# A change to a kernel

A Trainium2 kernel in Tile. Each change is traced through the code before it is run; then its result is given, and at the end why.

## The inputs

From the reference program:

~~~python
D_MODEL = 1024
BATCH = 1
SEQ = 256
DEPTH = 2
GRID_W = 64
CTX_LEN = 256
EPS = 1e-6
DEEPNORM_ALPHA = (2 * DEPTH) ** 0.25
DEEPNORM_BETA = (8 * DEPTH) ** -0.25
RET_HEADS = 8
RET_DK = 64
RET_DV = 128
RET_CHUNK = 128
RET_W = RET_HEADS * RET_DV
ATT_HEADS = 16
ATT_KV_HEADS = 4
ATT_DH = 64
ATT_W = ATT_HEADS * ATT_DH
Q_BLOCK = 128
ROPE_THETA = 10000.0
CONV_CH = 1024
CONV_K = 31
N_EXPERTS = 64
TOP_K = 8
N_GROUPS = 8
TOPK_GROUPS = 4
D_EXPERT = 256
D_SHARED = 256
ROUTED_SCALE = 2.5
MOE_BLOCK = 128
N_BRANCHES = 3
SPLIT_SIZES = (RET_HEADS * RET_DK, RET_HEADS * RET_DK, RET_W, RET_W,
               ATT_W, ATT_KV_HEADS * ATT_DH, ATT_KV_HEADS * ATT_DH,
               2 * CONV_CH, N_BRANCHES * D_MODEL)
D_IN = sum(SPLIT_SIZES)
kernel_name = 'hybrid_dit_retention_gqa_conformer_moe'
~~~

The reference program's inputs, by name, type and shape:

~~~text
x: float32 [1, 256, 1024]
c: float32 [1, 1024]
ctx: float32 [1, 256, 1024]
c_ctx: float32 [1024]
w_ada: float32 [2, 1024, 6144]
b_ada: float32 [2, 6144]
w_in: float32 [2, 1024, 9728]
ret_decay_logit: float32 [2, 2, 8]
att_q_norm: float32 [2, 64]
att_k_norm: float32 [2, 64]
conv_dw: float32 [2, 31, 1024]
conv_db: float32 [2, 1024]
conv_ln_g: float32 [2, 1024]
conv_ln_b: float32 [2, 1024]
w_ret_o: float32 [2, 1024, 1024]
w_att_o: float32 [2, 1024, 1024]
w_conv_o: float32 [2, 1024, 1024]
w_out: float32 [2, 1024, 1024]
ln1_g: float32 [2, 1024]
ln1_b: float32 [2, 1024]
w_router: float32 [2, 1024, 64]
router_bias: float32 [2, 64]
w_exp_gate: float32 [2, 64, 1024, 256]
w_exp_up: float32 [2, 64, 1024, 256]
w_exp_down: float32 [2, 64, 256, 1024]
w_sh_gate: float32 [2, 1024, 256]
w_sh_up: float32 [2, 1024, 256]
w_sh_down: float32 [2, 256, 1024]
ln2_g: float32 [2, 1024]
ln2_b: float32 [2, 1024]
~~~

## The kernel

This version passes the check below. Parts that the changes do not touch are left out, as marked.

~~~python
import numpy as np
from contextlib import ExitStack, contextmanager, nullcontext
import concourse.bass as bass
import concourse.tile as tile
from concourse import mybir
from concourse.bass import ds
F32 = mybir.dt.float32
FR = mybir.dt.float32r
BF = mybir.dt.bfloat16
I32 = mybir.dt.int32
AF = mybir.ActivationFunctionType
OP = mybir.AluOpType
AX = mybir.AxisListType
PSUM = bass.MemoryType.PSUM
DRAM = bass.MemoryType.DRAM
D = 1024
T = 256
L = 2
EPS = 1e-6
ALPHA = (2 * L) ** 0.25
NE = 64
BIG = 3.0e38
CAPS = {0: [240, 204, 168, 164, 160, 152, 148, 144, 140, 128, 124, 120, 120, 116, 112, 112, 108, 104, 100, 100, 92, 92, 88,
            88, 88, 88, 80, 76, 64, 64, 64, 64, 64, 64, 64, 64, 64, 64, 60, 60, 56, 56, 56, 48, 48, 48, 48, 48, 44, 44,
            44, 44, 40, 40, 36, 36, 36, 32, 32, 32, 28, 28, 28, 20],
        1: [144, 124, 112, 108, 104, 100, 88, 88, 84, 80, 76, 76, 64, 64, 64, 60, 60, 56, 52, 52, 52, 48, 44, 44, 40, 40, 40,
            40, 40, 40, 36, 36, 36, 36, 36, 32, 32, 32, 28, 28, 28, 28, 28, 24, 24, 24, 24, 20, 20, 20, 20, 20, 20, 16,
            16, 16, 16, 16, 16, 12, 12, 12, 12, 8]}
def blocks(cap):
    return [cap] if cap <= 128 else [128, cap - 128]
_C = {}
_off = 0
for _n, _w in (("ident", 128), ("upper", 128), ("iota", 256), ("iota64", 128), ("tok", 4),
               ("eid", 1), ("caps0", 64), ("caps1", 64), ("cos", 64), ("sin", 64),
               ("delta", 512), ("sel", 2), ("dummy", 2)):
    _C[_n] = (_off, _w)
    _off += _w
NCONST = _off
S_RQ, S_RK, S_RV, S_RG, S_AQ, S_AK, S_AV, S_CU, S_GT = 0, 2, 4, 8, 12, 16, 17, 18, 26
def body(ctx, tc, A, out, dbg=None):
    nc = tc.nc
    pe, act, dve, pool, sp = nc.tensor, nc.scalar, nc.vector, nc.gpsimd, nc.sync
    def mkpool(name, bufs, space=None):
        kw = {} if space is None else {"space": space}
        return ctx.enter_context(tc.tile_pool(name=name, bufs=bufs, **kw))
    consts = mkpool("consts", 1)
    wk = mkpool("work", 2)
    ps = mkpool("psum", 1, PSUM)
    dr = mkpool("dram", 1, DRAM)
    def dump(name, ap):
        if dbg is not None and name in dbg:
            sp.dma_start(dbg[name], ap)
    cst = consts.tile([128, NCONST], F32, name="cst")
    sp.dma_start(cst, A["consts"])
    def C(n, p=128):
        o, w = _C[n]
        return cst[:p, o:o + w]
    ident = C("ident")
    ones = consts.tile([128, 128], F32, name="ones")
    dve.memset(ones, 1.0)
    mean_d = consts.tile([128, 128], F32, name="mean_d")
    dve.memset(mean_d, 1.0 / D)
    mean_e = consts.tile([128, 128], F32, name="mean_e")
    dve.memset(mean_e, 1.0 / 128)
    ones_b = consts.tile([128, 128], BF, name="ones_b")
    dve.memset(ones_b, 1.0)
    upper_b = consts.tile([128, 128], BF, name="upper_b")
    dve.tensor_copy(upper_b, C("upper"))
    eps = consts.tile([128, 1], F32, name="eps")
    dve.memset(eps, EPS)
    cosT = C("cos").rearrange("p (t f) -> p t f", t=2)
    sinT = C("sin").rearrange("p (t f) -> p t f", t=2)
    nchunk = [0]
    def hilo(hi, lo, src, eng=dve):
        act.activation(hi, src, AF.Copy)
        eng.tensor_tensor(lo, src, hi, op=OP.subtract)
    last_dma = [None]
    W = {}
    @contextmanager
    def weight_pool(name, raw, parts, share=0):
        with tc.tile_pool(name=name, bufs=1) as p:
            W.update(pool=p, raw=raw, parts=parts, share=share)
            yield
    def chunk(ap, nk):
        p = W["pool"]
        w = p.tile([128, 2048], F32, name="raw", tag="raw", bufs=W["raw"])
        last_dma[0] = sp.dma_start(w, ap)
        r = []
        for j in range(2):
            hi = p.tile([128, 1024], FR, name="whi", tag="whi", bufs=W["parts"])
            lo = p.tile([128, 1024], FR, name="wlo", tag="wlo", bufs=W["parts"])
            nchunk[0] += 1
            hilo(hi, lo, w[:, j * 1024:j * 1024 + 1024], pool if W["share"] and nchunk[0] % W["share"] == 0 else dve)
            r.append(tuple(z.rearrange("p (k n) -> p k n", k=nk) for z in (hi, lo)))
        return r
    def slab(ap):
        return chunk(ap, 4)
    def bank(tag="mm", bufs=4):
        return ps.tile([128, 512], F32, name=tag, tag=tag, bufs=bufs)
    def mm(o, a, b, start, stop):
        ops = []
        for x, y in zip(a, b):
            ops += [(x[0], y[0]), (x[0], y[1])]
            if len(x) == 2:
                ops.append((x[1], y[0]))
        for i, (l_, r_) in enumerate(ops):
            pe.matmul(o, l_, r_, start=start and i == 0, stop=stop and i == len(ops) - 1)
    def rsqrt(o, var, n):
        act.activation(o, var, AF.Ln, bias=eps[:o.shape[0]], scale=n)
        act.activation(o, o, AF.Exp, scale=-0.5)
    cv = consts.tile([128, 8, 2], F32, name="cv")
    sp.dma_start(cv, A["cond"].rearrange("p (k n) -> p k n", k=8))
    act.activation(cv, cv, AF.Silu)
    cond = consts.tile([128, 8, 4], FR, name="condr")
    hilo(cond[:, :, 0:2], cond[:, :, 2:4], cv)
    modrow = dr.tile([L, 2, 6 * D], F32, name="modrow")
    modT = consts.tile([128, L, 2, 8, 2], F32, name="modT")
    def ada(l, c0, c1):
        for j in range(c0, c1):
            p = bank()
            for h, w in enumerate(slab(A["w_ada"][l * 24 + j])):
                mm(p[:4, :256], [(cond[:, 4 * h + k],) for k in range(4)], [(w[0][:, k], w[1][:, k]) for k in range(4)],
                   h == 0, h == 1)
            r = wk.tile([5, 256], F32, name="adarow", tag="adarow")
            sp.dma_start(r[4:5], A["b_ada"][l:l + 1, j * 256:j * 256 + 256])
            act.activation(r[0:4], p[:4, :256], AF.Copy)
            m = j // 4
            if m < 2:
                q = bank("aux", 2)
                for i in range(2):
                    pe.matmul(q[:, 2 * i:2 * i + 2], r[:, i * 128:i * 128 + 128], C("sel", 5), start=True, stop=True)
                k0 = 2 * (j % 4)
                dve.tensor_scalar(modT[:, l, m, k0:k0 + 2], q[:, :4].rearrange("p (a b) -> p a b", a=2),
                                  float(m), None, op0=OP.add)
            else:
                q = bank("aux", 2)
                pe.matmul(q[:2, :256], C("sel", 5), r, start=True, stop=True)
                s = wk.tile([2, 256], F32, name="adasum", tag="adasum")
                dve.tensor_scalar(s, q[:2, :256], 1.0 if m == 4 else 0.0, None, op0=OP.add)
                sp.dma_start(modrow[l, :, j * 256:j * 256 + 256], s)
    def bcast(P, ap, name, tag=None):
        t = P.tile([128, D], F32, name=name, tag=tag or name, bufs=1)
        sp.dma_start(t, ap.to_broadcast([128, D]))
        return t
    def mod_b(P, l, m, who):
        return bcast(P, modrow[l, who:who + 1, m * D:(m + 1) * D], f"mod{m}{who}", f"mod{m}{who if m == 2 or m == 5 else 0}")
    lg = consts.tile([128, L * 16], F32, name="lg")
    sp.dma_start(lg, A["decay"].to_broadcast([128, L * 16]))
    e_, s_, s2, t_ = (consts.tile([128, L * 16], F32, name=n) for n in ("e_", "s_", "s2", "t_"))
    act.activation(t_, lg, AF.Abs)
    act.activation(e_, t_, AF.Exp, scale=-1.0)
    dve.tensor_scalar(s_, e_, 2.0, None, op0=OP.add)
    dve.reciprocal(s_, s_)
# ... lines 154 to 159 left out
    dve.tensor_tensor(t_, t_, s_, op=OP.mult)
    dve.tensor_scalar(lg, lg, 0.0, None, op0=OP.min)
    dve.scalar_tensor_tensor(lg, t_, -2.0, lg, op0=OP.mult, op1=OP.add)
    lgx = consts.tile([128, 3, L * 8], F32, name="lgx")
# ... lines 164 to 168 left out
    h2d = dr.tile([512, D], F32, name="h2d")
    yd = dr.tile([512 + 256, D], F32, name="yd")
    xd = dr.tile([512, D], F32, name="xd")
    x1d = dr.tile([512, D], F32, name="x1d")
    def actt(name):
        return wk.tile([128, 512], F32, name=name, tag="act", bufs=3)
    def pool_of(name):
        return tc.tile_pool(name=name, bufs=1)
    def modulate(l, rows):
        hT = []
        for k in range(8):
            p = bank("tr", 2)
            for t in range(4):
                pe.transpose(p[:, t * 128:t * 128 + 128], rows[t][:, k * 128:k * 128 + 128], ident)
            h_ = actt("h_")
            for w in range(2):
                dve.tensor_scalar(h_[:, w * T:w * T + T], p[:, w * T:w * T + T], modT[:, l, 1, k, w:w + 1],
                                  modT[:, l, 0, k, w:w + 1], op0=OP.mult, op1=OP.add)
            hi = wk.tile([128, 512], FR, name="hh", tag="hT", bufs=16)
            lo = wk.tile([128, 512], FR, name="hl", tag="hT", bufs=16)
            hilo(hi, lo, h_)
            hT.append((hi, lo))
        return hT
    def row(name):
        return wk.tile([128, D], F32, name=name, tag="row", bufs=4)
    h4 = lambda z: z.rearrange("p a (h e) -> p a h e", e=64)
    def rope(P, o, src):
        nh = src.shape[2]
        c_ = cosT[:, :, None, :].to_broadcast([128, 2, nh, 32])
        s__ = sinT[:, :, None, :].to_broadcast([128, 2, nh, 32])
        x1, x2 = src[:, :, :, 0:32], src[:, :, :, 32:64]
        for o_, y1, y2, op in ((o[:, :, :, 0:32], c_, s__, OP.subtract), (o[:, :, :, 32:64], s__, c_, OP.add)):
            tmp = P.tile([128, 2, nh, 32], F32, name="rtmp", tag="rtmp", bufs=2)
            dve.tensor_tensor(o_, x1, y1, op=OP.mult)
            dve.tensor_tensor(tmp, x2, y2, op=OP.mult)
            dve.tensor_tensor(o_, o_, tmp, op=op)
    def mix(l, hT):
        NQ = 512 if l == 0 else T
        NT = NQ // 128
        NS = NQ // T
        B2 = 1 if l == 0 else 2
        x_src = A["tokens"] if l == 0 else xd
        def wi(s):
            return slab(A["w_in"][l * 38 + s])
        def wo(i, s):
            return slab(A["w_o"][(l * 4 + i) * 4 + s])
        def projT(w, n):
            o = [bank(), bank()]
            for h in range(2):
                for c in range(2):
                    mm(o[c][:, :n], [tuple(z[:, k, c * 128:c * 128 + 128] for z in w[h]) for k in range(4)],
                       [tuple(z[:, :n] for z in hT[4 * h + k]) for k in range(4)], h == 0, h == 1)
            return o
        def proj(w, src, nt):
            o = [bank().rearrange("p (a b) -> p a b", a=2) for _ in range(nt // 2)]
            for t in range(nt):
                for h in range(2):
                    mm(o[t // 2][:, t % 2], [tuple(z[:, t * 128:t * 128 + 128] for z in src[4 * h + k]) for k in range(4)],
                       [tuple(z[:, k] for z in w[h]) for k in range(4)], h == 0, h == 1)
            return o
        merged = []
        with pool_of(f"mix{l}") as M:
            def newT():
                return [tuple(M.tile([128, NQ], FR, name="bT", tag="bT", bufs=16) for _ in range(2)) for _ in range(8)]
            def merge(br, bT):
                for s in range(4):
                    gate = projT(wi(S_GT + br * 4 + s), NQ)
                    sg = []
                    for i in range(2):
                        sg.append(actt("sg")[:, :NQ])
                        act.activation(sg[i], gate[i][:, :NQ], AF.Sigmoid)
                    w = wo(br, s)
                    b = [bank(), bank()]
                    for h in range(2):
                        for c in range(2):
                            mm(b[c][:, :NQ], [tuple(z[:, k, c * 128:c * 128 + 128] for z in w[h]) for k in range(4)],
                               [bT[4 * h + k] for k in range(4)], h == 0, h == 1)
                    for i in range(2):
                        if len(merged) < 8:
                            if i == 0:
                                mg = row("mg")
                            m = mg[:, i * NQ:i * NQ + NQ]
                            dve.tensor_tensor(m, b[i][:, :NQ], sg[i], op=OP.mult)
                            merged.append(m)
                        else:
                            m = merged[2 * s + i]
                            dve.tensor_tensor(sg[i], b[i][:, :NQ], sg[i], op=OP.mult)
# ... lines 256 to 284 left out
    def norm(x_, gb, bb):
        st = wk.tile([128, 2, 6], F32, name="bst", tag="bst")
        mv = wk.tile([128, 4], F32, name="mv", tag="mv")
        for i in range(2):
            dve.bn_stats(st[:, i], x_[:, i * 512:i * 512 + 512])
        dve.bn_aggr(mv[:, 0:2], st)
        rsqrt(mv[:, 2:3], mv[:, 1:2], 1.0)
        dve.scalar_tensor_tensor(mv[:, 3:4], mv[:, 0:1], -1.0, mv[:, 2:3], op0=OP.mult, op1=OP.mult)
        act.activation(x_, x_, AF.Identity, bias=mv[:, 3:4], scale=mv[:, 2:3])
        dve.tensor_tensor(x_, x_, gb, op=OP.mult)
        pool.tensor_tensor(x_, x_, bb, op=OP.add)
    def conv(l, P, NQ, NS, proj_t, newT):
        cpk = P.tile([128, 8, 34], F32, name="cpk")
# ... lines 298 to 300 left out
        ys = []
        for t in range(8):
# ... lines 303 to 305 left out
            G = P.tile([128, NS, T + 30], F32, name="G", tag="G", bufs=2)
# ... lines 307 to 309 left out
            y = P.tile([128, NQ], F32, name="cy", tag="cy", bufs=8)
# ... lines 311 to 329 left out
    def retention(l, P, NQ, NS, NT, B2, proj_r, proj_t, newT):
        bT = newT()
        delta = C("delta").rearrange("p (j i) -> p j i", j=2)
        def two(name, dt=F32):
            return P.tile([128, 2, T], dt, name=name, tag=name, bufs=B2)
# ... lines 335 to 350 left out
        for half in range(2):
            qT, kT = [], []
            for s0, nt, dst in ((S_RQ, NT, qT), (S_RK, 4, kT)):
                bs = proj_r(s0 + half, nt)
                z = P.tile([128, 4, 256], F32, name="z", tag="z", bufs=B2)
# ... lines 356 to 358 left out
                for pr in range(2):
# ... lines 360 to 362 left out
                    hi = P.tile([128, nt * 128], FR, name="rqk", tag=f"rqk{s0}", bufs=4)
                    lo = P.tile([128, nt * 128], FR, name="rqk", tag=f"rqk{s0}", bufs=4)
                    hilo(hi[:, :nt * 128], lo[:, :nt * 128], p[:, :nt * 128])
                    dst.append((hi, lo))
            for pr in range(2):
                vb = proj_r(S_RV + half * 2 + pr, 4)
                vh = P.tile([128, 4, 256], FR, name="vh", tag="vh", bufs=B2)
                vl = P.tile([128, 4, 256], FR, name="vl", tag="vl", bufs=B2)
# ... lines 371 to 374 left out
                for hh in range(2):
                    rgs.append(P.tile([128, NQ], F32, name="rg", tag="rg", bufs=2))
                    act.activation(rgs[hh], gt[hh][:, :NQ], AF.Silu)
                for hh in range(2):
# ... lines 379 to 398 left out
                    y = P.tile([128, NQ], F32, name="ry", tag="ry", bufs=B2)
# ... lines 400 to 413 left out
    def attention(l, P, NQ, NS, NT, B2, proj_r, newT):
        nrm = P.tile([128, 2, 64], F32, name="nrm")
        sp.dma_start(nrm.rearrange("p a e -> p (a e)"), A["qk_norm"][l:l + 1].to_broadcast([128, 128]))
        def rms(o, b, which):
            sq = actt("sq").rearrange("p (a h e) -> p a h e", a=2, h=4)
            act.activation(sq, b, AF.Square)
            ss = P.tile([128, 2, 4], F32, name="ss", tag="ss", bufs=2)
            dve.tensor_reduce(ss, sq, axis=AX.X, op=OP.add)
            rsqrt(ss, ss, 1.0 / 64)
            dve.tensor_tensor(o, b, ss[:, :, :, None].to_broadcast([128, 2, 4, 64]), op=OP.mult)
            dve.tensor_tensor(o, o, nrm[:, which, None, None, :].to_broadcast([128, 2, 4, 64]), op=OP.mult)
        def heads(s, nt, which):
            bs = proj_r(s, nt)
            z = P.tile([128, 4, 256], F32, name="z", tag="z", bufs=B2)
            zn = P.tile([128, 2, 256], F32, name="zn", tag="zn", bufs=B2)
            rms(h4(zn), h4(bs[0]), which)
            rope(P, h4(z[:, 0:2]), h4(zn))
            if nt == 4:
                rms(h4(z[:, 2:4]), h4(bs[1]), which)
            return z
        def turned(z, pr, nt, n, tag, bufs):
            p = bank("tr", 2)
            for t in range(nt):
                pe.transpose(p[:, t * 128:t * 128 + 128], z[:, t, pr * 128:pr * 128 + 128], ident)
            hi = P.tile([128, n], FR, name=tag, tag=tag, bufs=bufs)
            lo = P.tile([128, n], FR, name=tag, tag=tag, bufs=bufs)
            hilo(hi, lo, p[:, :n])
            return hi, lo
# ... lines 442 to 444 left out
        vh = P.tile([128, 4, 256], FR, name="avh")
        vl = P.tile([128, 4, 256], FR, name="avl")
# ... lines 447 to 449 left out
        for s in range(4):
            z = heads(S_AQ + s, NT, 0)
            g = s // 2
            for pr in range(2):
                qh, ql = turned(z, pr, NT, NQ, "aqT", 4)
                dst = bT[2 * s + pr]
                for w in range(NS):
# ... lines 457 to 459 left out
                    for hh in range(2):
                        o = 64 * hh
                        pth = P.tile([128, 4, T], FR, name="pth", tag="pth", bufs=B2)
                        ptl = P.tile([128, 4, T], FR, name="ptl", tag="ptl", bufs=B2)
                        for qt in range(2):
# ... lines 465 to 468 left out
                            st = P.tile([128, 2], F32, name="st", tag="st", bufs=4)
# ... lines 470 to 488 left out
    def route(l, NT, hT, K, R):
        NQ = NT * 128
        def keep(name, shape, dt=F32):
            return K.tile(shape, dt, name=name)
        def rt(name, shape, dt=F32):
            return R.tile(shape, dt, name=name)
# ... lines 495 to 534 left out
        for t in range(NT):
            dve.max(et[:, t], sel[:, t])
            dve.match_replace(m[:, t], et[:, t], sel[:, t], BIG)
        dve.tensor_tensor(m, m, sel, op=OP.not_equal)
# ... lines 539 to 542 left out
        gsum = rt("gsum", [128, NT])
        dve.tensor_reduce(gsum, gate, axis=AX.X, op=OP.add)
        dve.reciprocal(gsum, gsum)
        dve.tensor_scalar(gate, gate, 2.5, None, op0=OP.mult)
# ... lines 547 to 553 left out
        dve.scalar_tensor_tensor(key, cp[:64, 0:64], 64.0, C("iota", 64)[:, 0:64], op0=OP.mult, op1=OP.subtract)
        dve.scalar_tensor_tensor(kcol, cp[:64, 64:65], 64.0, C("eid", 64), op0=OP.mult, op1=OP.subtract)
        dve.tensor_scalar(key, key, kcol, None, op0=OP.is_gt)
        dve.tensor_reduce(rank, key, axis=AX.X, op=OP.add)
        perm = rt("perm", [64, 64])
        dve.tensor_scalar(perm, C("iota", 64)[:, 0:64], rank, None, op0=OP.is_equal)
        ep = bank("aux", 2)
        pe.matmul(ep[0:1, 0:64], C("eid", 64), perm, start=True, stop=True)
        eid = keep("eid", [1, 64], I32)
        dve.tensor_copy(eid, ep[0:1, 0:64])
        pp = bank("aux", 2)
        for t in range(NT):
            for u in range(t + 1):
                pe.matmul(pp[:, t * 64:t * 64 + 64], upper_b if u == t else ones_b, mb[:, u], start=u == 0, stop=u == t)
        posm = top.rearrange("p t g e -> p t (g e)")
        dve.scalar_tensor_tensor(posm, tiles(pp), 1.0, m, op0=OP.add, op1=OP.mult)
        dve.tensor_scalar(posm, posm, 1.0, None, op0=OP.subtract)
        pos, gts = keep("pos", [128, NT, 64]), keep("gts", [128, NT, 64])
        for src, dst in ((posm, pos), (gate, gts)):
            p = bank("tr", 2)
            for t in range(NT):
                pe.transpose(p[:64, t * 128:t * 128 + 128], src[:, t], ident)
            tmp = actt("ptmp")
            act.activation(tmp[:64, :NQ], p[:64, :NQ], AF.Copy)
            q = bank("aux", 2)
            for t in range(NT):
                pe.matmul(q[:, t * 64:t * 64 + 64], tmp[:64, t * 128:t * 128 + 128], perm, start=True, stop=True)
            act.activation(dst, tiles(q), AF.Copy)
        vals = keep("vals", [128, NT, 64, 3])
        pool.tensor_copy(vals[:, :, :, 0], C("tok")[:, :NT, None].to_broadcast([128, NT, 64]))
        pool.memset(vals[:, :, :, 1:2], 1.0)
        pool.tensor_copy(vals[:, :, :, 2], gts)
        over = keep("over", [128, NT, 64])
        dve.tensor_tensor(over, pos, C(f"caps{l}")[:, None, :].to_broadcast([128, NT, 64]), op=OP.is_ge)
        ov = rt("ov", [128, 1])
        dve.tensor_reduce(ov, over, axis=AX.XY, op=OP.add)
        op_ = bank("aux", 2)
        pe.matmul(op_[:, 0:1], ones, ov, start=True, stop=True)
        ovi = keep("ovi", [128, 1], I32)
        dve.tensor_copy(ovi, op_[:, 0:1])
        dve.tensor_tensor(over, over, gts, op=OP.mult)
        return eid, pos, vals, over, ovi
    def moe(l, xr):
        NT = len(xr)
        xs = []
        NQ = NT * 128
        NS = NT // 2
        caps = CAPS[l]
        with pool_of(f"moe{l}") as K, ExitStack() as es:
            with pool_of(f"route{l}") as R:
                hT = [[None] * 4 for _ in range(NS)]
                for w in range(NS):
                    m4, m3 = mod_b(R, l, 4, w), mod_b(R, l, 3, w)
                    hs = []
                    for t in (2 * w, 2 * w + 1):
                        h_ = R.tile([128, D], F32, name="h2", tag="h2", bufs=2)
                        dve.tensor_tensor(h_, xr[t], m4, op=OP.mult)
                        dve.tensor_tensor(h_, h_, m3, op=OP.add)
                        act.dma_start(h2d[t * 128:t * 128 + 128], h_)
                        hs.append(h_)
                    for c in range(4):
                        p = bank("tr", 2)
# ... lines 616 to 619 left out
                        hi = wk.tile([128, 2, T], FR, name="h2h", tag="hT", bufs=16)
                        lo = wk.tile([128, 2, T], FR, name="h2l", tag="hT", bufs=16)
                        hilo(hi, lo, p.rearrange("p (k n) -> p k n", k=2))
                        hT[w][c] = (hi, lo)
                eid, pos, vals, over, ovi = route(l, NT, hT, K, R)
            def weights(src, j):
                return chunk(src[:, j * 2048:j * 2048 + 2048], 2)
            def halves_gu(w, h, o, xh):
                for i in range(2):
                    mm(o, [xh(4 * h + 2 * i + k) for k in range(2)], [tuple(z[:, k] for z in w[i]) for k in range(2)],
                       h == 0 and i == 0, h == 1 and i == 1)
            def swiglu(o, b, n):
                sg = K.tile([128, 256], F32, name="sgl", tag="sgl", bufs=2)
                act.activation(sg[:n], b[:n, 0:256], AF.Silu)
                dve.tensor_tensor(o[:n], b[:n, 256:512], sg[:n], op=OP.mult)
            def hidden_T(hid, n):
                p = bank("tr", 2)
                for f in range(2):
                    pe.transpose(p[:, f * n:f * n + n], hid[:n, f * 128:f * 128 + 128], ident[:n, :n])
                return p[:, :2 * n].rearrange("p (f n) -> p f n", f=2)
            def hid_tiles():
                return [K.tile([128, 2, 128], FR, name="hid2", tag="hid2", bufs=8) for _ in range(2)]
            def dense(src, use):
                bks = [bank() for _ in range(NT)]
                for h in range(2):
                    w = weights(src, h)
                    for t in range(NT):
                        halves_gu(w, h, bks[t], lambda k: tuple(z[:, k % 2, t % 2 * 128:t % 2 * 128 + 128]
                                                                for z in hT[t // 2][k // 2]))
                sh = []
                for t in range(NT):
                    hid = K.tile([128, 256], F32, name="hid", tag="hid", bufs=2)
                    swiglu(hid, bks[t], 128)
                    hh, hl = hid_tiles()
                    hilo(hh, hl, hidden_T(hid, 128))
                    sh.append((hh, hl))
                w = weights(src, 2)
                for c in range(2):
                    for t in range(NT):
                        o = bank()
                        mm(o, [tuple(z[:, f] for z in sh[t]) for f in range(2)],
                           [tuple(z[:, f] for z in w[c]) for f in range(2)], True, True)
                        use(t, c, o)
            ysh = [row("ysh") for _ in range(NT)]
            def put(t, c, o):
                act.activation(ysh[t][:, c * 512:c * 512 + 512], o, AF.Copy)
            dense(A["w_shared"][l], put)
            for t in range(NT):
                act.dma_start(yd[t * 128:t * 128 + 128], ysh[t])
            flag = nc.values_load(ovi[0:1, 0:1], min_val=0, max_val=8 * NQ)
            with tc.If(flag > 0):
                acc = [row(f"acc{t}") for t in range(NT)]
                for t in range(NT):
                    sp.dma_start(acc[t], yd[t * 128:t * 128 + 128])
                with tc.For_i(0, 64, 1) as s:
                    e = sp.value_load(eid[0:1, ds(s, 1)], min_val=0, max_val=63)
                    gcol = K.tile([128, 4], F32, name="gcol", tag="gcol", bufs=2)
                    dve.tensor_copy(gcol[:, :NT], over[:, :, ds(s, 1)].rearrange("p t o -> p (t o)"))
                    def add(t, c, o):
                        cs = slice(c * 512, c * 512 + 512)
                        dve.scalar_tensor_tensor(acc[t][:, cs], o, gcol[:, t:t + 1], acc[t][:, cs],
                                                 op0=OP.mult, op1=OP.add)
                    dense(A["w_exp"][ds(e + l * 64, 1)].rearrange("o p n -> p (o n)"), add)
                for t in range(NT):
                    sp.dma_start(yd[t * 128:t * 128 + 128], acc[t])
            E = es.enter_context(pool_of(f"slots{l}"))
            xgs = []
            for i in range(3):
                xgs.append(E.tile([128, D], F32, name=f"xg{i}"))
                pool.memset(xgs[i], 0.0)
            turn = [0]
            def tables(s0, n):
                r = {}
                for b in range(2):
                    need = [s for s in range(s0, s0 + n) if len(blocks(caps[s])) > b]
                    if not need:
                        continue
                    tp = bank("aux", 2)
                    for s in need:
                        oh = E.tile([128, NT, 128], F32, name="oh", tag="oh", bufs=2)
                        io = C("iota64") if blocks(caps[s])[b] <= 64 else C("iota")[:, 0:128]
                        dve.scalar_tensor_tensor(oh, io[:, None, :].to_broadcast([128, NT, 128]), b * 128.0,
                                                 pos[:, :, s:s + 1].to_broadcast([128, NT, 128]),
                                                 op0=OP.add, op1=OP.is_equal)
                        j = (s - s0) * 3
                        for t in range(NT):
                            pe.matmul(tp[:, j:j + 3], oh[:, t], vals[:, t, s], start=t == 0, stop=t == NT - 1)
                    m = len(need)
                    tab = E.tile([128, n, 3], F32, name="tab", tag="tab", bufs=4)
                    act.activation(tab[:, :m], tp[:, :3 * m].rearrange("p (s c) -> p s c", c=3), AF.Copy)
                    ix = E.tile([128, n, 2], I32, name="ix", tag="ix", bufs=4)
                    fx = E.tile([128, n], F32, name="fx", tag="fx", bufs=2)
                    dve.tensor_copy(ix[:, :m, 0], tab[:, :m, 0])
                    dve.tensor_scalar(fx[:, :m], tab[:, :m, 1], -1.0, C("dummy")[:, b:b + 1], op0=OP.add, op1=OP.mult)
                    dve.tensor_tensor(ix[:, :m, 1], tab[:, :m, 0], fx[:, :m], op=OP.subtract)
                    r[b] = (tab, ix)
                return r
            def gathered(ix, j, rows_):
                n = 64 if rows_ <= 64 else rows_
                xg = xgs[turn[0] % 3]
                turn[0] += 1
                pool.indirect_dma_start(out=xg[:rows_], out_offset=None, in_=h2d[:],
                                        in_offset=bass.IndirectOffsetOnAxis(ap=ix[:rows_, j, 0:1], axis=0))
                xt = [wk.tile([128, 4, 128], FR, name="xg2", tag="hT", bufs=16) for _ in range(2 if n == 64 else 4)]
                for c in range(2):
                    p = bank("tr", 2)
                    for k in range(4):
                        pe.transpose(p[:, k * n:k * n + n], xg[:n, (4 * c + k) * 128:(4 * c + k) * 128 + 128],
                                     ident[:n, :n])
                    pv = p[:, :4 * n].rearrange("p (k n) -> p k n", k=4)
                    if n == 64:
                        hilo(xt[c][:, :, 0:64], xt[c][:, :, 64:128], pv)
                    else:
                        hilo(xt[c][:, :, :n], xt[2 + c][:, :, :n], pv)
                if n == 64:
                    return lambda k: (xt[k // 4][:, k % 4],)
                return lambda k: (xt[k // 4][:, k % 4, :n], xt[2 + k // 4][:, k % 4, :n])
            GN = 8
            for s0 in range(0, 64, GN):
                tabs = tables(s0, GN)
                for s in range(s0, s0 + GN):
                    j = s - s0
                    blk = blocks(caps[s])
                    nb = len(blk)
                    ns = [64 if n <= 64 else n for n in blk]
                    with (tc.issue_after(last_dma[0].ins) if s else nullcontext()):
                        e = sp.value_load(eid[0:1, s:s + 1], min_val=0, max_val=63)
                    src = A["w_exp"][ds(e + l * 64, 1)].rearrange("o p n -> p (o n)")
                    xh = [gathered(tabs[b][1], j, blk[b]) for b in range(nb)]
                    o = [bank() for _ in range(nb)]
                    for h in range(2):
                        w = weights(src, h)
                        for b in range(nb):
                            halves_gu(w, h, o[b][:128 if ns[b] == 64 else ns[b]], xh[b])
                    sh = []
                    for b in range(nb):
                        n = ns[b]
                        hid = K.tile([128, 256], F32, name="hid", tag="hid", bufs=2)
                        if n == 64:
                            hs_ = E.tile([64, 512], F32, name="hs_", tag="hs_", bufs=2)
                            act.activation(hs_, o[b][64:128], AF.Copy)
                            dve.tensor_tensor(hs_, o[b][0:64], hs_, op=OP.add)
                            swiglu(hid, hs_, 64)
                            hh, _ = hid_tiles()
                            hilo(hh[:, :, 0:64], hh[:, :, 64:128], hidden_T(hid, 64))
                            sh.append((hh,))
                        else:
                            swiglu(hid, o[b], n)
                            hh, hl = (z[:, :, :n] for z in hid_tiles())
                            hilo(hh, hl, hidden_T(hid, n))
                            sh.append((hh, hl))
                    w = weights(src, 2)
                    ys = [row("y") for _ in range(nb)]
                    for c in range(2):
                        cs = slice(c * 512, c * 512 + 512)
                        for b in range(nb):
                            y, tab, n = ys[b], tabs[b][0], ns[b]
                            yo = bank()
                            mm(yo[:128 if n == 64 else n], [tuple(z[:, f] for z in sh[b]) for f in range(2)],
                               [tuple(z[:, f] for z in w[c]) for f in range(2)], True, True)
                            if n == 64:
                                act.activation(y[:64, cs], yo[64:128], AF.Copy, scale=tab[64:128, j, 2:3])
                                dve.scalar_tensor_tensor(y[:64, cs], yo[:64], tab[:64, j, 2:3], y[:64, cs],
                                                         op0=OP.mult, op1=OP.add)
                            else:
                                act.activation(y[:n, cs], yo[:n], AF.Copy, scale=tab[:n, j, 2:3])
                    for b in range(nb):
                        n = blk[b]
                        pool.indirect_dma_start(out=yd[:], in_=ys[b][:n], in_offset=None, compute_op=OP.add,
                                                out_offset=bass.IndirectOffsetOnAxis(ap=tabs[b][1][:n, j, 1:2], axis=0))
            es.close()
            with pool_of(f"post2{l}") as P:
                gb, bb = bcast(P, A["ln"][l, 2:3], "lng"), bcast(P, A["ln"][l, 3:4], "lnb")
                g5 = [mod_b(P, l, 5, w) for w in range(NS)]
                for t in range(NT):
                    f = P.tile([128, D], F32, name="f", tag="f", bufs=2)
                    sp.dma_start(f, yd[t * 128:t * 128 + 128])
                    dump(f"f_{l}_{t}", f)
                    pool.tensor_tensor(f, f, g5[t // 2], op=OP.mult)
                    xs.append(row("x2"))
                    sp.dma_start(xs[t], x1d[t * 128:t * 128 + 128])
                    dve.scalar_tensor_tensor(xs[t], xs[t], ALPHA, f, op0=OP.mult, op1=OP.add)
                    norm(xs[t], gb, bb)
                    dst = xd if l == 0 else out
                    act.dma_start(dst[t * 128:t * 128 + 128], xs[t])
        return xs
    with pool_of("start") as P:
        z = P.tile([128, D], F32, name="z0")
        dve.memset(z, 0.0)
        for a in range(2):
            act.dma_start(yd[512 + a * 128:640 + a * 128], z)
    with weight_pool("w_ada", 8, 8):
        ada(0, 0, 24)
        ada(1, 0, 24)
    rows = []
    for t in range(4):
        rows.append(row("x_"))
        sp.dma_start(rows[t], A["tokens"][t * 128:t * 128 + 128])
    for l in range(L):
        with weight_pool(f"w_mix{l}", 4, 4):
            rows = mix(l, modulate(l, rows))
        with weight_pool(f"w_moe{l}", 4, 8, 6):
            rows = moe(l, rows)
def constants():
    c = np.zeros((128, NCONST), np.float32)
    def put(n, v):
        o, w = _C[n]
        c[:, o:o + w] = v
# ... lines 828 to 832 left out
    put("tok", np.arange(4)[None] * 128 + p[:, None])
    put("eid", p[:, None])
    put("caps0", np.array(CAPS[0])[None])
    put("caps1", np.array(CAPS[1])[None])
# ... lines 837 to 852 left out
def pack(i):
    g = {k: np.asarray(v) for k, v in i.items()}
    def slabs(w):
        l, d, n = w.shape
        return w.reshape(l, 8, 128, n // 256, 256).transpose(0, 3, 2, 1, 4).reshape(l * (n // 256), 128, 2048)
# ... lines 858 to 878 left out
    def ffn(wg, wu, wd):
        n = wg.shape[0]
        gu = np.concatenate([wg, wu], -1).reshape(n, 8, 128, 512).transpose(0, 2, 1, 3).reshape(n, 128, 4096)
        return np.concatenate([gu, wd.reshape(n, 2, 128, 2, 512).transpose(0, 2, 3, 1, 4).reshape(n, 128, 2048)], 2)
    a["w_exp"] = ffn(*(g[k].reshape((L * NE,) + g[k].shape[2:]) for k in ("w_exp_gate", "w_exp_up", "w_exp_down")))
    a["w_shared"] = ffn(g["w_sh_gate"], g["w_sh_up"], g["w_sh_down"])
    return {k: np.ascontiguousarray(v) for k, v in a.items()}
def kernel(**inputs):
    import concourse.bacc as bacc
    from concourse.bass_utils import run_bass_kernel_spmd
    a = pack(inputs)
    nc = bacc.Bacc("TRN2", target_bir_lowering=False, num_devices=1)
    A = {k: nc.dram_tensor(f"in_{k}", v.shape, mybir.dt.from_np(v.dtype), kind="ExternalInput").ap() for k, v in a.items()}
    out = nc.dram_tensor("out_0", (T, D), F32, kind="ExternalOutput").ap()
    with tile.TileContext(nc) as tc, ExitStack() as ctx:
        body(ctx, tc, A, out)
    r = run_bass_kernel_spmd(nc, [{f"in_{k}": v for k, v in a.items()}], core_ids=[0])
    return np.asarray(r.results[0]["out_0"]).reshape(1, T, D)
~~~

## The check

Each version is built for the chip and then run in the instruction-level simulator with its race detector on. The run must end, and the outputs must be finite and agree with the reference within bounds. A version can fail by a data race, a semaphore race, a deadlock, NaN or inf, wrong values, a read of memory that it has not written, or a refusal by the build. The simulator fills memory that was never written with NaN and refuses most reads of bytes that still belong to an earlier tile. Tile gives a tile its slot at its first write; tiles of one tag take their slots in the order in which the code first writes them, while other ready work may be reordered; a deadlock over slots is found when the kernel is built.

## Change 1, to the kernel above

~~~diff
--- before.py
+++ after.py
@@ -74,25 +74,24 @@
     def hilo(hi, lo, src, eng=dve):
         act.activation(hi, src, AF.Copy)
         eng.tensor_tensor(lo, src, hi, op=OP.subtract)
-    last_dma = [None]
     W = {}
     @contextmanager
     def weight_pool(name, raw, parts, share=0):
         with tc.tile_pool(name=name, bufs=1) as p:
             W.update(pool=p, raw=raw, parts=parts, share=share)
             yield
+    def load(ap):
+        w = W["pool"].tile([128, 2048], F32, name="raw", tag="raw", bufs=W["raw"])
+        sp.dma_start(w, ap)
+        return w
+    def piece(w, j, nk):
+        hi, lo = (W["pool"].tile([128, 1024], FR, name=n, tag=n, bufs=W["parts"]) for n in ("whi", "wlo"))
+        nchunk[0] += 1
+        hilo(hi, lo, w[:, j * 1024:j * 1024 + 1024], pool if W["share"] and nchunk[0] % W["share"] == 0 else dve)
+        return tuple(z.rearrange("p (k n) -> p k n", k=nk) for z in (hi, lo))
     def chunk(ap, nk):
-        p = W["pool"]
-        w = p.tile([128, 2048], F32, name="raw", tag="raw", bufs=W["raw"])
-        last_dma[0] = sp.dma_start(w, ap)
-        r = []
-        for j in range(2):
-            hi = p.tile([128, 1024], FR, name="whi", tag="whi", bufs=W["parts"])
-            lo = p.tile([128, 1024], FR, name="wlo", tag="wlo", bufs=W["parts"])
-            nchunk[0] += 1
-            hilo(hi, lo, w[:, j * 1024:j * 1024 + 1024], pool if W["share"] and nchunk[0] % W["share"] == 0 else dve)
-            r.append(tuple(z.rearrange("p (k n) -> p k n", k=nk) for z in (hi, lo)))
-        return r
+        w = load(ap)
+        return [piece(w, j, nk) for j in range(2)]
     def slab(ap):
         return chunk(ap, 4)
     def bank(tag="mm", bufs=4):
@@ -684,7 +683,7 @@
                     sp.dma_start(yd[t * 128:t * 128 + 128], acc[t])
             E = es.enter_context(pool_of(f"slots{l}"))
             xgs = []
-            for i in range(3):
+            for i in range(4):
                 xgs.append(E.tile([128, D], F32, name=f"xg{i}"))
                 pool.memset(xgs[i], 0.0)
             turn = [0]
@@ -714,12 +713,14 @@
                     dve.tensor_tensor(ix[:, :m, 1], tab[:, :m, 0], fx[:, :m], op=OP.subtract)
                     r[b] = (tab, ix)
                 return r
-            def gathered(ix, j, rows_):
-                n = 64 if rows_ <= 64 else rows_
-                xg = xgs[turn[0] % 3]
+            def fetch(ix, j, rows_):
+                xg = xgs[turn[0] % len(xgs)]
                 turn[0] += 1
                 pool.indirect_dma_start(out=xg[:rows_], out_offset=None, in_=h2d[:],
                                         in_offset=bass.IndirectOffsetOnAxis(ap=ix[:rows_, j, 0:1], axis=0))
+                return xg
+            def turned(xg, rows_):
+                n = 64 if rows_ <= 64 else rows_
                 xt = [wk.tile([128, 4, 128], FR, name="xg2", tag="hT", bufs=16) for _ in range(2 if n == 64 else 4)]
                 for c in range(2):
                     p = bank("tr", 2)
@@ -735,58 +736,105 @@
                     return lambda k: (xt[k // 4][:, k % 4],)
                 return lambda k: (xt[k // 4][:, k % 4, :n], xt[2 + k // 4][:, k % 4, :n])
             GN = 8
-            for s0 in range(0, 64, GN):
-                tabs = tables(s0, GN)
-                for s in range(s0, s0 + GN):
-                    j = s - s0
-                    blk = blocks(caps[s])
-                    nb = len(blk)
-                    ns = [64 if n <= 64 else n for n in blk]
-                    with (tc.issue_after(last_dma[0].ins) if s else nullcontext()):
-                        e = sp.value_load(eid[0:1, s:s + 1], min_val=0, max_val=63)
-                    src = A["w_exp"][ds(e + l * 64, 1)].rearrange("o p n -> p (o n)")
-                    xh = [gathered(tabs[b][1], j, blk[b]) for b in range(nb)]
-                    o = [bank() for _ in range(nb)]
-                    for h in range(2):
-                        w = weights(src, h)
-                        for b in range(nb):
-                            halves_gu(w, h, o[b][:128 if ns[b] == 64 else ns[b]], xh[b])
-                    sh = []
-                    for b in range(nb):
-                        n = ns[b]
-                        hid = K.tile([128, 256], F32, name="hid", tag="hid", bufs=2)
-                        if n == 64:
-                            hs_ = E.tile([64, 512], F32, name="hs_", tag="hs_", bufs=2)
-                            act.activation(hs_, o[b][64:128], AF.Copy)
-                            dve.tensor_tensor(hs_, o[b][0:64], hs_, op=OP.add)
-                            swiglu(hid, hs_, 64)
-                            hh, _ = hid_tiles()
-                            hilo(hh[:, :, 0:64], hh[:, :, 64:128], hidden_T(hid, 64))
-                            sh.append((hh,))
-                        else:
-                            swiglu(hid, o[b], n)
-                            hh, hl = (z[:, :, :n] for z in hid_tiles())
-                            hilo(hh, hl, hidden_T(hid, n))
-                            sh.append((hh, hl))
-                    w = weights(src, 2)
-                    ys = [row("y") for _ in range(nb)]
-                    for c in range(2):
-                        cs = slice(c * 512, c * 512 + 512)
-                        for b in range(nb):
-                            y, tab, n = ys[b], tabs[b][0], ns[b]
-                            yo = bank()
-                            mm(yo[:128 if n == 64 else n], [tuple(z[:, f] for z in sh[b]) for f in range(2)],
-                               [tuple(z[:, f] for z in w[c]) for f in range(2)], True, True)
-                            if n == 64:
-                                act.activation(y[:64, cs], yo[64:128], AF.Copy, scale=tab[64:128, j, 2:3])
-                                dve.scalar_tensor_tensor(y[:64, cs], yo[:64], tab[:64, j, 2:3], y[:64, cs],
-                                                         op0=OP.mult, op1=OP.add)
-                            else:
-                                act.activation(y[:n, cs], yo[:n], AF.Copy, scale=tab[:n, j, 2:3])
-                    for b in range(nb):
-                        n = blk[b]
-                        pool.indirect_dma_start(out=yd[:], in_=ys[b][:n], in_offset=None, compute_op=OP.add,
-                                                out_offset=bass.IndirectOffsetOnAxis(ap=tabs[b][1][:n, j, 1:2], axis=0))
+            tabs, xhs, os_, hids, shs = {}, {}, {}, {}, {}
+            regs = {}
+            order = []
+            for s in range(65):
+                order += [(s, 0), (s, 1)] if s < 64 else []
+                order += [(s - 1, 2)] if s else []
+            raws, parts = [], []
+            def ahead(n_raw, n_parts):
+                while len(raws) < min(n_raw, len(order)):
+                    s, j = order[len(raws)]
+                    if s not in regs:
+                        regs[s] = sp.value_load(eid[0:1, s:s + 1], min_val=0, max_val=63)
+                    src = A["w_exp"][ds(regs[s] + l * 64, 1)].rearrange("o p n -> p (o n)")
+                    raws.append(load(src[:, j * 2048:j * 2048 + 2048]))
+                while len(parts) < min(n_parts, 2 * len(raws)):
+                    parts.append(piece(raws[len(parts) // 2], len(parts) % 2, 2))
+            used = [0]
+            def take():
+                q = used[0]
+                used[0] += 1
+                ahead((q + LP + 1) // 2 + LR, q + LP + 1)
+                return parts[q]
+            LP, LR = 6, 3
+            def blk(s):
+                return blocks(caps[s])
+            def start(s):
+                if s >= 64:
+                    return
+                if s % GN == 0:
+                    tabs[s // GN] = tables(s, GN)
+                xhs[s] = [fetch(tabs[s // GN][b][1], s % GN, n) for b, n in enumerate(blk(s))]
+            def finish_in(s):
+                if s < 64:
+                    xhs[s] = [turned(xg, n) for xg, n in zip(xhs[s], blk(s))]
+            def gate_up(s, i):
+                if s >= 64:
+                    return
+                if i == 0:
+                    os_[s] = [bank() for _ in blk(s)]
+                w = take()
+                for b, n in enumerate(blk(s)):
+                    xh = xhs[s][b]
+                    mm(os_[s][b][:128 if n <= 64 else n], [xh(2 * i + k) for k in range(2)],
+                       [tuple(z[:, k] for z in w) for k in range(2)], i == 0, i == 3)
+            def activate(s):
+                if s >= 64:
+                    return
+                hids[s] = []
+                for b, n in enumerate(blk(s)):
+                    o = os_[s][b]
+                    hid = K.tile([128, 256], F32, name="hid", tag="hid", bufs=3)
+                    if n <= 64:
+                        hs_ = E.tile([64, 512], F32, name="hs_", tag="hs_", bufs=2)
+                        act.activation(hs_, o[64:128], AF.Copy)
+                        dve.tensor_tensor(hs_, o[0:64], hs_, op=OP.add)
+                        swiglu(hid, hs_, 64)
+                    else:
+                        swiglu(hid, o, n)
+                    hids[s].append(hid)
+            def turn_hidden(s):
+                if s < 0:
+                    return
+                shs[s] = []
+                for hid, n in zip(hids[s], blk(s)):
+                    n = max(n, 64)
+                    hh, hl = (z[:, :, :n] for z in hid_tiles())
+                    hilo(hh, hl, hidden_T(hid, n))
+                    shs[s].append((hh, hl))
+            def down(s):
+                if s < 0:
+                    return
+                j = s % GN
+                ys = [row("y") for _ in blk(s)]
+                for c in range(2):
+                    w = take()
+                    cs = slice(c * 512, c * 512 + 512)
+                    for b, n in enumerate(blk(s)):
+                        m = max(n, 64)
+                        yo = bank()
+                        mm(yo[:m], [tuple(z[:, f] for z in shs[s][b]) for f in range(2)],
+                           [tuple(z[:, f] for z in w) for f in range(2)], True, True)
+                        act.activation(ys[b][:n, cs], yo[:n], AF.Copy, scale=tabs[s // GN][b][0][:n, j, 2:3])
+                for b, n in enumerate(blk(s)):
+                    pool.indirect_dma_start(out=yd[:], in_=ys[b][:n], in_offset=None, compute_op=OP.add,
+                                            out_offset=bass.IndirectOffsetOnAxis(ap=tabs[s // GN][b][1][:n, j, 1:2], axis=0))
+            with tc.manual_schedule():
+                ahead(LR, 0)
+                for s in range(2):
+                    start(s)
+                finish_in(0)
+                for s in range(65):
+                    gate_up(s, 0)
+                    turn_hidden(s - 1)
+                    for i in range(1, 4):
+                        gate_up(s, i)
+                    start(s + 2)
+                    activate(s)
+                    down(s - 1)
+                    finish_in(s + 1)
             es.close()
             with pool_of(f"post2{l}") as P:
                 gb, bb = bcast(P, A["ln"][l, 2:3], "lng"), bcast(P, A["ln"][l, 3:4], "lnb")
~~~

### Trace

1. The diff, hunk by hunk.
- Hunk 1: `last_dma` removed; `chunk` split into `load` (tag `raw`) and `piece` (tags `whi`, `wlo`); same shapes and bufs.
- Hunk 2: `xgs` grows from 3 to 4 tiles of [128, 1024] F32 in pool `slots{l}`.
- Hunk 3: `gathered` split into `fetch` (indirect DMA into `xgs[turn % 4]`) and `turned` (tags `tr`, `hT`).
- Hunk 4: the slot loop becomes a software pipeline under `tc.manual_schedule()`; weights prefetched by `ahead` with LP = 6, LR = 3; `issue_after` removed; `hid` bufs 3; hidden hi and lo are no longer packed for small blocks; tags `mm`, `aux`, `tab`, `ix`, `hid2`, `row`.

2. `load` and `piece`. Both tiles carry an explicit name and tag, `hilo` writes them before any matmul, and the `nchunk` count is unchanged. For the other callers `chunk` emits the same instructions as before.

3. The tag `hid` in pool `K`. `dense` is unchanged and holds `hid = K.tile([128, 256], F32, name="hid", tag="hid", bufs=2)`. It is called for the shared expert and again inside `tc.For_i`, both before the new loop. The new `activate` holds `hid = K.tile([128, 256], F32, name="hid", tag="hid", bufs=3)`. Same pool, same tag, two slot counts. Before the change both sites said 2. A tag is one set of `bufs` slots. In the printed code every shared tag repeats one count: `hT` 16 at four sites, `aux` 2, `tr` 2, `act` 3, `row` 4, `z` B2. Two readings exist: the second request is refused while tracing, or one count holds. Step 4 tests the second reading.

4. Lifetime of `hid`. `activate(s)` writes one tile per block at the end of trip s; `turn_hidden(s)` reads them in trip s+1, right after `gate_up(s + 1, 0)` and before `activate(s + 1)`. At most 2 tiles are live (two-block slots 0 to 9 of layer 0: caps 240 to 140 give two blocks for s = 0..8; cap 128 at s = 9 gives one, so the range is 0 to 8). Two slots would serve, so the count only matters as a conflict of declarations.

5. Order of weight pieces. `order` = (0,0), (0,1), (1,0), (1,1), (0,2), (2,0), (2,1), (1,2), ..., (63,2): 192 raws, 384 parts. Trip 0 takes q = 0..3, and `down(-1)` returns. Trip 1 takes q = 4..7 from (1,0), (1,1), then q = 8, 9 from (0,2). Trip 64 skips `gate_up` and takes q = 382, 383. Piece i of gate-up holds k = 2i, 2i+1, matching `xh(2 * i + k)`. Consumption follows `order` throughout.

6. Slots of `whi`/`wlo`, bufs 8 from `weight_pool(f"w_moe{l}", 4, 8, 6)`. `take` at q creates parts up to q+6, whose slot held part q-2. Its matmuls are already traced. Seven are live, one is spare.

7. Slots of `raw`, bufs 4. `ahead((q + 7) // 2 + 3, q + 7)`.
- Start: `ahead(3, 0)` loads raws 0..2.
- q = 0: n_raw = 6, so raws 3, 4, 5 are loaded before any `piece` is traced. Raw 4 needs the slot of raw 0, freed by parts 0 and 1, which come later in the code.
- q = 1: n_raw = 7; raw 6 needs raw 2, freed by parts 4, 5, traced at q = 0.
- q = 3: raw 7 needs raw 3, parts 6, 7, traced by q = 1.
Can the wait at q = 0 close a cycle? The load sits on `sp`; parts 0 to 3 run on `act`, `dve` and at times `pool`, and need only raws 0, 1 and free part slots. Nothing they need stands behind raw 4 on the `sp` queue. Part 6 needs raw 3, already issued. With per-engine queues it resolves. What `manual_schedule` does with a slot whose release is traced later is not defined in the printed code; a build-time slot deadlock stays possible here.

8. Registers. `value_load` lost its `issue_after`. In traced order `regs[s]` lives from (s,0) to (s,2), so at most two are live. If the order were free, 64 loads could bunch up and exhaust registers at build time.

9. PSUM `mm`, bufs 4, two-block slots. Trip s: `os_[s]` takes 2 banks, read by `activate(s)`; `down(s - 1)` takes 4 `yo` in turn: two free slots, then the two of `os_[s]`, whose readers are traced earlier. Trip s+1 takes slots whose `yo` copies are traced. Each block accumulates in its own bank with `start` at i == 0 only. `tr` and `aux` tiles are read directly after their writes. No group shares a bank.

10. `xgs` ring of 4. Slots 0, 1 use xg0..3; `finish_in(0)` reads xg0, xg1. In trip 0 `start(2)` rewrites xg0, xg1 after that read, and `finish_in(1)` reads xg2, xg3. In trip s, the unread data belong to s+1 and s+2: at most 4 blocks. With single blocks only 2 are live. No gather overwrites unread rows; rows beyond `rows_` come from `pool.memset(xgs[i], 0.0)` or older gathers under the same name.

11. `hT`, `hid2`, `row`, `tab`, `ix`. `finish_in(s + 1)` needs 8 `hT` tiles at most, after all `gate_up(s)` reads: 16 suffice. `hid2`: 4 tiles per slot of 8. `row`: 2 per slot of 4. `tables(8, 8)` is traced in trip 6 while group 0 is read until trip 8: group 0 holds 2 `tab`, group 1 holds 2 (s = 8 has a second block), total 4 of 4. Group 2 is traced in trip 14, after group 0 ends. This fits exactly.

12. Small blocks. `hid[:64]` is written by `swiglu(hid, hs_, 64)`; `hidden_T(hid, 64)` reads 64 rows; `hilo` writes `[:, :, :64]` of both tiles and `mm` reads the same views. `yo[:64]` is written, `yo[:n]` read, scaled by `tab[:n, j, 2:3]`; `ys[b][:n]` is written and scattered. Second blocks under 64 rows, such as 12 at s = 8, follow the same path. The scatters all name `yd[:]`, so Tile orders them.

13. Space. Growth is one `xg` (4096 B) and one `hid` (1024 B) per partition. The peak total cannot be formed, since route and mix are partly left out.

14. Weighing. Values, ring lifetimes and reads close in steps 5, 6 and 9 to 12. The open points are all at build time. First met is the tag `hid`, declared with `bufs=2` in `dense` and `bufs=3` in `activate` in one pool; it arises on every schedule, while tracing layer 0, before any slot allocation. Second is the `raw` wait at q = 0, a possible slot deadlock found later. Space and registers rank third. The forecast is a refusal by the build over the conflicting `hid` declaration.

Verdict before the run: the build refuses it (chance of passing: 27 in 100).

### Result

The version was refused by the build.

~~~text
AssertionError: In a pool, same tags must have the same bufs, align_bytes and offset, but bufs 3 != 2 or align_bytes 32 != 32 or offset None != None for hid
  line 942, in kernel: body(ctx, tc, A, out)
  line 870, in body: rows = moe(l, rows)
  line 835, in moe: activate(s)
  line 789, in activate: hid = K.tile([128, 256], F32, name="hid", tag="hid", bufs=3)
~~~

## Trying a fix

Step 3 found it: the message's `bufs 3 != 2 ... for hid` sets the 3 requested by `activate` against the 2 of `dense` in pool `K`. A repair needs one count; by step 4 two slots serve, so `activate` takes 2, and pool `K` keeps its size during routing.

~~~diff
--- before.py
+++ after.py
@@ -787,5 +787,5 @@
                 for b, n in enumerate(blk(s)):
                     o = os_[s][b]
-                    hid = K.tile([128, 256], F32, name="hid", tag="hid", bufs=3)
+                    hid = K.tile([128, 256], F32, name="hid", tag="hid", bufs=2)
                     if n <= 64:
                         hs_ = E.tile([64, 512], F32, name="hs_", tag="hs_", bufs=2)
~~~

Both requests for `hid` now say 2, and `turn_hidden(s)` is traced before `activate(s + 1)` reuses the slots, so the refusal ends. A hidden fault may follow: at q = 0 raws 4 and 5 are traced before any piece frees one of the 4 `raw` slots, which a fixed order may not resolve. The fourth `xg` still adds 4096 bytes per partition. These two risks leave the outcome near even. Chance of passing: 50 in 100.

The patched version passed the check.

The run confirms that one count of 2 for `hid` ends the refusal. It also shows that the `raw` wait at q = 0 and the fourth `xg` pass the check; the patched version was not run on a chip. The patch cures the fault and gives up the third `hid` slot. "A repair needs one count" holds only while the two calls share the tag and the pool. Another repair, 3 slots in `dense`, was not tried, so its space stays open.

## Why change 1 failed

The rule comes from the build's message: tiles of one tag in one pool must agree in `bufs`, `align_bytes` and offset. The first request, in the unchanged `dense`, is traced before the slot loop. Before the change that loop asked for `hid` with the same count as `dense`, and that agreement protected both sites.

On a chip. The build refuses this version, so no program exists and nothing reaches a chip.

The trace in hindsight. Steps 3 and 14 decided it: the message confirms the reading that a second count is refused while tracing. Step 4 holds as well, since the patched version passed with two slots.

Step 3 is false in "`hT` 16 at four sites": the printed code has five, two in `modulate` and three in `moe`, which are those of `h2h`, `h2l` and `xg2`. Step 4 first wrote "slots 0 to 9" and corrected itself to 0 to 8. Step 9 is too wide in "No group shares a bank": in `tables` up to eight accumulation groups write columns `j:j + 3` of one `tp` bank, one after another, and the patched version keeps this.

The patched version keeps `ahead`, `take`, LP = 6 and LR = 3, so neither the `raw` wait of step 7 nor the register doubt of step 8 stopped it. It also keeps the four-tile `xgs` ring of step 10, which passed. Of the space in step 13, the `xg` part fits; the growth of `hid` was taken back and not run.

To carry over. When a change alters `bufs`, `align_bytes`, the offset or the tag on a tile call, or adds a tile call, find every other call with that tag in the same pool, unchanged helpers included, and confirm that `bufs`, `align_bytes` and offset agree; a different value needs its own tag or pool.
